# A change to a kernel

A Trainium2 kernel in raw Bass. Each change is traced through the code before it is run; then its result is given, and at the end why.

## The inputs

From the reference program:

~~~python
D_MODEL = 1024
BATCH = 1
SEQ = 256
DEPTH = 2
GRID_W = 64
CTX_LEN = 256
EPS = 1e-6
POOL_WINDOWS = (2, 4, 8, 16)
POOL_GROUPS = 4
POOL_GROUP_DIM = D_MODEL // 16
POOL_WIDTH = POOL_GROUPS * POOL_GROUP_DIM
SGU_CHUNK = 128
SGU_HEADS = 4
SGU_HEAD_DIM = D_MODEL // 16
SGU_WIDTH = SGU_HEADS * SGU_HEAD_DIM
NA_HEAD_DIM = 64
NA_HEADS = D_MODEL // 128
NA_WIDTH = NA_HEADS * NA_HEAD_DIM
NA_KH = 8
NA_KW = 16
ROPE_THETA = 10000.0
N_BRANCH = 3
D_FF = 4 * D_MODEL
P_END = POOL_WIDTH
U_END = P_END + SGU_WIDTH
VS_END = U_END + SGU_WIDTH
Q_END = VS_END + NA_WIDTH
K_END = Q_END + NA_WIDTH
V_END = K_END + NA_WIDTH
PROJ_COLS = V_END + N_BRANCH * D_MODEL
SPLIT_POINTS = (P_END, U_END, VS_END, Q_END, K_END, V_END)
N_MIXERS = 3
D_FF_2 = 4 * D_MODEL
NORM_EPS = 1e-6
ROPE_BASE = 10000.0
A_HEADS = 8
A_DQK = D_MODEL // (2 * A_HEADS)
A_DV = D_MODEL // A_HEADS
A_CHUNK = 128
A_IN = 2 * A_HEADS * A_DQK + A_HEADS * A_DV + D_MODEL + 4 * A_HEADS
SWA_HEADS = 16
def setup_inputs(seed=0):
    out = dict(first_inputs(seed))
    for name, value in second_inputs(seed + 1).items():
        if name != "x":
            out[name + "_2"] = value
    return out
def setup_inputs(seed=0):
    import zlib
    import numpy as np
    out = dict(_drawn_inputs(seed))
    spreads = {}
    factors = {'na_rpb': 7.042,
     'norm_mix_2': 6.592,
     'norm_ffn_2': 4.599,
     'mlstm_head_norm_2': 8.0,
     'swa_sink_2': 8.0,
     'final_norm_2': 2.797}
    for name, (base, spread) in spreads.items():
        noise = np.random.default_rng([zlib.crc32(name.encode()), seed]).standard_normal(out[name].shape)
        drawn = base * np.exp(spread * noise) if base else spread * noise
        out[name] = jnp.asarray(drawn.astype(out[name].dtype))
    for name, factor in factors.items():
        out[name] = (out[name] * factor).astype(out[name].dtype)
    return out
~~~

## The kernel

This version passes the check below. Parts that the changes do not touch are left out, as marked.

~~~python
from contextlib import ExitStack
import numpy as np
import concourse.bass as bass
from concourse import mybir
F32 = mybir.dt.float32
F32R = mybir.dt.float32r
ALU = mybir.AluOpType
ACT = mybir.ActivationFunctionType
AX_X = mybir.AxisListType.X
P = 128
D = 1024
KC = D // P
LAT = 256
CTX = 256
ALL = LAT + CTX
# ... lines 16 to 19 left out
HD = 64
QSCALE = HD ** -0.5
# ... lines 22 to 25 left out
SLOTS = 4
TILE = 2048
MH = 8
# ... lines 29 to 33 left out
V_FIN = V_N2 + 4 * KC
V_PS = V_FIN + 2 * KC
V_HN = V_PS + 4
V_GB = V_HN + MH
V_END = V_GB + 1
A_SGU, A_WP = 0, 512
A_ROPE, A_MASK = 768, 1280
A_SB, A_ROT = 1792, 1920
A_MF, A_LOG = 0, 1024
A_SIZE = 2048
def make_plan():
    phases = []
    hunits = []
    bank_of, nth = [], []
# ... lines 48 to 50 left out
        for _ in range(count):
# ... lines 52 to 57 left out
    def phase(kind, tiles=(), units=0, mods=(), per=1, at=None, splits=0, extra=None, banks=(0, 1, 2, 3), halves=(), **kw):
        ph = dict(kind=kind, norm=n["norm"], head=n["head"], x=n["x"], s=n["s"], u=n["u"], mu=n["mu"], **kw)
        mods = list(mods)
        steps = []
        for i, e in enumerate(tiles):
            st = dict(s=n["s"] if e is not None else None, u=n["u"], units=e or 0, mods=[], modu=None,
                      half=i in halves, extra=(extra or {}).get(i, ()))
            n["s"] += e is not None
            add_units((e or 0) + len(st["extra"]), banks)
            if at is None or i in at:
                st["mods"], mods = mods[:per], mods[per:]
                if any(half for _, _, half in st["mods"]):
                    st["modu"] = n["mu"]
                    n["mu"] += 1
            steps.append(st)
        assert not mods
        add_units(units, banks)
        n["x"] += splits
        ph.update(steps=steps, end=n["u"])
        if kind == "to_h":
            hunits[:] = [st["u"] + c for st in steps for c in range(st["units"])]
        if kind == "norm":
            ph["hunits"] = list(hunits)
            ph["squares"] = {0: "first", 5: "switch"}.get(n["norm"], "layer")
            ph["sq"], ph["sq7"] = n["sq"], n["sq7"]
            n["sq"] += ph["squares"] != "switch"
            n["sq7"] += ph["squares"] == "layer"
        phases.append(ph)
        return ph
# ... lines 87 to 92 left out
    for layer in range(4):
# ... lines 94 to 96 left out
        base = dict(layer=layer, block=block, l=l, cols=cols)
# ... lines 98 to 100 left out
        if block == 0:
# ... lines 102 to 108 left out
            phase("post", tiles=(2, 2, 2, 4, 4), splits=KC, mods=blocks(0, 6, 8) if l == 0 else (), heads=heads, **base)
            phase("to_h", tiles=(2,) * 4, src="y", gate=2, name="w_o", mods=blocks(0, 8, 10) if l == 0 else (), **base)
        elif l == 0:
            phase("m_in", tiles=(1,) + (2,) * 4 + (4,), halves=(0,), mods=blocks(2, 6, 8), at=range(1, 5), **base)
            phase("m_heads", tiles=(2, 4, 2, 4, 2, 4, 2), banks=(0, 1, 2), splits=KC, **base)
# ... lines 114 to 123 stand in the diff
            0: (blocks(0, 10, 12) + blocks(1, 0, 6), range(16), blocks(1, 6, 12) + blocks(2, 0, 2), range(16)),
            1: (blocks(2, 2, 4), range(0, 16, 4), blocks(2, 4, 6), range(1, 16, 4)),
            2: (blocks(2, 10, 12) + blocks(3, 0, 6), range(16), blocks(3, 6, 12), range(12)),
            3: ((), (), (), ())}[layer]
        phase("ff1", tiles=(2,) * 16, mods=in_ff1, at=at1, **base)
        phase("to_h", tiles=((0,) * 7 + (4,)) * 2, splits=16, mods=in_ff2, at=at2, src="ff", gate=5, name="ff2", **base)
# ... lines 130 to 133 left out
def build(nc, io):
    plan, bank_of, nth = make_plan()
    ctx = ExitStack()
    with ctx:
        def sb(name, shape, dtype=F32):
            return ctx.enter_context(nc.sbuf_tensor(name, shape, dtype))
        def sem(name):
            return ctx.enter_context(nc.semaphore(name))
# ... lines 142 to 147 left out
        m_h = sb("m_h", [P, KC, 512], F32R)
# ... lines 149 to 152 left out
        bias = sb("bias", [P, 2, 512])
# ... lines 154 to 161 left out
        aux = sb("aux", [P, A_SIZE])
# ... lines 163 to 175 left out
        rinv = sb("rinv", [P, 4, 2])
        lnst = sb("lnst", [P, 4, 4])
# ... lines 178 to 183 stand in the diff
        v_tm = big[:, 8:12, :]
        uT = big[:, 12:14, :]
        p_tm = big[:, 14:16, :].rearrange("p a n -> p (a n)").rearrange("p (t n) -> p t n", t=4)
        yT = work[:, 2:6, :].rearrange("p b (c n) -> p (b c) n", c=2)
        gate = big[:, 12:16, :]
# ... lines 189 to 204 left out
        sq_ = big[:, 0:8, 0:LAT]
        sk = big[:, 8:10, :]
        sv = big[:, 10:12, :].rearrange("p a n -> p (a n)").rearrange("p (t n) -> p t n", t=4)
# ... lines 208 to 227 left out
        s_aux = sem("tables_loaded")
        s_unit = sem("unit_done")
        s_free = [sem(f"bank_evacuated_{i}") for i in range(4)]
# ... lines 231 to 242 left out
        s_pool = sem("pool_step")
# ... lines 244 to 248 left out
        s_exp = sem("exp_done")
        s_prob = sem("probs_ready")
# ... lines 251 to 256 stand in the diff
        s_pv = sem("pv_done")
        s_o = sem("attn_out_ready")
# ... lines 259 to 288 left out
        s_out = sem("out_stored")
# ... lines 290 to 292 left out
        def view8(t):
            return t.rearrange("p (k n) -> p k n", k=8)
        def view4(t):
            return t.rearrange("p (k n) -> p k n", k=4)
        def query_tile(t):
            w, i, jj = io["swa_w_in_2"][0], t // 2, t % 2
            split_src.append([
                (lambda t, d=P * j + HD * half: view8(t)[:, :, d:d + HD],
                 rows(w[:, 512 * i + 256 * half + HD * (2 * jj + j):512 * i + 256 * half + HD * (2 * jj + j) + HD]))
                for half in range(2) for j in range(2)])
# ... lines 303 to 306 left out
        for ph in plan:
# ... lines 308 to 336 left out
                        whole(w, 1024 + 256 * i)
                    whole(w, 2048 + 256 * i)
# ... lines 339 to 349 stand in the diff
            elif ph["name"] == "ff2":
                w = io["w_ff2" if b == 0 else "ffn_w2_2"][l]
# ... lines 352 to 365 left out
        def push_mods(mods):
            for key in mods:
# ... lines 368 to 370 left out
                if key not in by_pe:
                    what, count = "mod", 1 + sum(x[0] == "mod" for x in stream)
                elif half:
                    what, count = "mod_pe_end", b + 1
                else:
                    what, count = "mod_pe", b // 2 + 1
# ... lines 377 to 383 left out
        for ph in plan:
# ... lines 385 to 392 left out
        for t, (_, _, parts) in enumerate(stream):
# ... lines 394 to 396 left out
        for ph in plan:
# ... lines 398 to 411 left out
        def wait_units(eng, n):
            for b in range(4):
                done = bank_of[:n].count(b)
                if done > 0:
                    eng.wait_ge(s_free[b], done)
        def wait_unit(eng, u):
            eng.wait_ge(s_free[bank_of[u]], nth[u] + 1)
        def segs(width):
            return [(0, slice(0, LAT))] + ([(1, slice(LAT, ALL))] if width == ALL else [])
        def rope_chunk(ph, c):
            if ph["block"] == 0:
                return (qT if c < 4 else kT)[:, c % 4, 0:LAT]
            return sq_[:, c, :] if c < 8 else sk[:, c - 8, 0:LAT]
        def head_parts(ph, i):
            kind, hh = ph["heads"][i]
            base, ch = HD * (hh % 2), hh // 2
            if kind == "lat":
                qs, ks, vs, nk = slice(0, LAT), slice(0, ALL), v_tm[:, 0:4, HD * hh:HD * hh + HD], ALL
            else:
# ... lines 431 to 438 stand in the diff
            hh = 8 * (u // 8) + (u // 2) % 4
            return t[:, hh:hh + 5:4]
# ... lines 441 to 458 left out
        before = None
        for ph in plan:
# ... lines 461 to 466 left out
        def mod_vectors(key):
            layer, b, _ = key
# ... lines 469 to 473 left out
        def _(sp):
# ... lines 475 to 477 left out
            def send(upto):
                for t in range(sent[0], upto):
                    if t >= SLOTS:
                        what, count, _ = stream[t - SLOTS]
# ... lines 482 to 534 left out
        AUX_LANDED = [112, 224, 240, 288]
        CONST = 32
        @block.tensor
        def _(pe):
            pe.wait_ge(s_vec, 48)
            def tile(st):
                pe.wait_ge(s_wl, 2 * st["s"] + 1)
                return w_h[:, st["s"] % 2, :], w_l[:, st["s"] % 2, :]
            def second_half(st):
                pe.wait_ge(s_wl, 2 * st["s"] + 2)
            def bank(u):
                if nth[u] > 0:
                    pe.wait_ge(s_free[bank_of[u]], nth[u])
                return PS[:, bank_of[u], :]
            def product(out, stat, mov, start, stop):
                kw = dict(skip_group_check=True)
                nc.tensor.matmul(out, stat[0], mov[0], start=start, stop=False, **kw)
                nc.tensor.matmul(out, stat[0], mov[1], start=False, stop=False, **kw)
                return nc.tensor.matmul(out, stat[1], mov[0], start=False, stop=stop, **kw)
            def fm(st, u, w, c, src, n, ks=range(KC), wait_input=None):
                out = bank(u)[:, 0:n]
                for k in ks:
                    if k == KC // 2:
                        second_half(st)
                    if wait_input is not None:
                        pe.wait_ge(s_xl, wait_input + k + 1)
                    mm = product(out, [view8(x)[:, k, c] for x in w], [x[:, 0:n] for x in src(k)],
                                 k == ks[0], k == ks[-1])
                mm.then_inc(s_unit, 1)
# ... lines 564 to 571 left out
            def first_tile(st, need, token_major=False, view=view8, width=None):
                w, n_units = tile(st), st["units"]
                n = width or cols
                outs = [bank(st["u"] + j) for j in range(n_units)]
                for k in range(KC):
# ... lines 577 to 579 left out
                    for j in range(n_units):
# ... lines 581 to 586 left out
                        if k == KC - 1:
                            mm.then_inc(s_unit, 1)
# ... lines 589 to 610 left out
            def from_a(k):
                return a_h[:, k, :], a_l[:, k, :]
            def from_m(k):
                return m_h[:, k, :], m_l[:, k, :]
            def from_y(k):
                return from_m(k) if k < 4 else from_a(k)
            def turned_unit(ph, c):
                if ph["block"] == 0:
                    return ph["steps"][3 + c // 2]["u"] + c % 2
# ... lines 620 to 626 stand in the diff
                                 ).then_inc(s_mms, 1)
            def small_unit(ph, u, what, i):
                if what == "rope":
                    wait_unit(pe, turned_unit(ph, i))
                    nc.tensor.matmul(bank(u)[:, 0:LAT], aux[:, A_ROT:A_ROT + P], rope_chunk(ph, i),
                                     start=True, stop=True).then_inc(s_unit, 1)
                elif what == "pool":
# ... lines 634 to 641 left out
                    mm.then_inc(s_unit, 1)
                elif what == "wp":
                    wait_unit(pe, ph["steps"][4]["u"] + 2 + i)
                    wp = aux[:, A_WP + P * i:A_WP + P * i + P]
                    nc.tensor.matmul(bank(u)[:, 0:cols], wp, pooled[:, i, 0:cols],
                                     start=True, stop=True).then_inc(s_unit, 1)
                else:
# ... lines 649 to 663 left out
                    mm.then_inc(s_unit, 1)
            for ph in plan:
# ... lines 666 to 695 left out
                    first_tile(ph["steps"][0], ph["x"] - KC, token_major=True)
# ... lines 697 to 710 left out
                    first_tile(ph["steps"][0], ph["x"] - KC)
# ... lines 712 to 716 left out
                elif kind in ("mix", "post"):
# ... lines 718 to 733 left out
                    def values(i, head0):
                        x = head0 + i
                        _, _, v, out_base, nk, _ = head_parts(ph, i)
# ... lines 737 to 760 left out
                    if kind == "mix":
                        steps = ph["steps"]
                        per = n // 4
                        def dense(j):
                            g, r = divmod(j, per)
                            if per == 4:
                                gates(steps[3 * g + r // 2], (r % 2,))
                            else:
                                gates(steps[3 * g + r], (0, 1))
                            if r == per - 1:
                                branches(steps[3 * g + 2])
# ... lines 772 to 775 left out
                        else:
                            wait_unit(pe, heads_in[7]["u"] + heads_in[7]["units"])
# ... lines 778 to 790 left out
                    else:
                        for i, st in enumerate(ph["steps"]):
                            if i < 3:
                                gates(st, (0, 1))
                                if i == 0:
                                    pe.wait_ge(s_o, ph["head"])
                            else:
                                w = tile(st)
                                for c in range(4):
                                    out = bank(st["u"] + c)[:, 0:cols]
                                    for k in range(4):
                                        if k == 2:
                                            second_half(st)
                                        mm = product(out, [view4(x)[:, k, P * c:P * c + P] for x in w],
                                                     [x[:, 0:cols] for x in from_m(4 + k)], k == 0, k == 3)
# ... lines 806 to 814 stand in the diff
                                if ks[0]:
                                    mean_square(MH - 1)
                                for k in ks:
                                    if k == KC // 2:
                                        second_half(st)
                                    pe.wait_ge(s_xl, ph["x"] - KC + k + 1)
                                    for c in range(2):
                                        out = PS[:, bank_of[st["u"] + c], 0:cols] if k else bank(st["u"] + c)[:, 0:cols]
                                        mm = product(out, [view8(x)[:, k, P * c:P * c + P] for x in w],
                                                     [x[:, 0:cols] for x in from_m(k)], k == 0, k == KC - 1)
                                        if k == KC - 1:
                                            mm.then_inc(s_unit, 1)
                            mod_unit(st)
# ... lines 828 to 834 stand in the diff
                        u = ph["steps"][8 * i + 7]["u"]
                        for kb in range(8):
# ... lines 837 to 840 left out
                            for c in range(4):
# ... lines 842 to 848 left out
                                if kb == 7:
                                    mm.then_inc(s_unit, 1)
# ... lines 851 to 864 left out
                    first_tile(ph["steps"][0], ph["x"] - KC, False, gate_view)
# ... lines 866 to 875 left out
                elif kind == "m_heads":
# ... lines 877 to 879 left out
                    def qk(b):
# ... lines 881 to 884 left out
                        base = HD * (hh % 2)
# ... lines 886 to 888 left out
                    def turn(b):
# ... lines 890 to 912 left out
                    def dense(b):
                        if piece(b) is None:
                            return
                        i, q = piece(b)
                        st = ph["steps"][i]
                        w = tile(st)
                        if i % 2:
                            tokm(st, st["u"] + q, w, q)
                        else:
                            j, half = divmod(q, 2)
                            uu = st["u"] + j
                            out = PS[:, bank_of[uu], :] if half else bank(uu)
                            if half:
                                second_half(st)
                            for k in range(4 * half, 4 * half + 4):
                                mm = product(out, [view8(x)[:, k, P * j:P * j + P] for x in w], from_a(k), k == 0, k == 7)
                            if half:
                                mm.then_inc(s_unit, 1)
# ... lines 931 to 943 left out
                elif kind == "s_in":
                    first_tile(ph["steps"][0], ph["x"] - KC, width=ALL)
                    for i, st in enumerate(ph["steps"][1:], 1):
                        w, u = tile(st), st["u"]
                        for j in range(st["units"]):
                            if i == 1:
# ... lines 950 to 956 stand in the diff
                elif kind == "s_heads":
# ... lines 958 to 965 stand in the diff
                                             sk[HD * a:HD * a + HD, ch // 4, :], start=True, stop=False,
                                             skip_group_check=True)
                        for a in range(2):
                            mm = nc.tensor.matmul(S[:, a, 0:LAT], ident_r, mask_r[:, qt, :], start=False, stop=True,
                                                  skip_group_check=True)
# ... lines 971 to 979 stand in the diff
                        pe.wait_ge(s_pta, x0 + 2 * p + 2)
                        if p:
                            pe.wait_ge(s_o, p0 + p)
# ... lines 983 to 1015 stand in the diff
            steps = [0]
# ... lines 1017 to 1020 left out
            def copy_unit(u, out, src_cols, func=ACT.Copy, m=P, **kw):
                act.wait_ge(s_unit, u + 1)
                nc.scalar.activation(out, PS[0:m, bank_of[u], src_cols], func, **kw).then_inc(s_free[bank_of[u]], 1)
# ... lines 1024 to 1027 left out
            def round_w(n):
                if n >= NSPLIT or n < rounded[0]:
                    return
                rounded[0] = n + 1
                raw = raw_slot(act, split_raw[n])
                if n >= 2:
                    act.wait_ge(*release[n - 2])
                for c in split_cols(n):
                    nc.scalar.activation(w_h[:, n % 2, c], raw[:, c], ACT.Copy).then_inc(s_wh, 1)
            def round_half(n, i):
                rounded[0] = n + i
                raw = raw_slot(act, split_raw[n])
                act.wait_ge(*release[n - 2])
                c = split_cols(n)[i]
                nc.scalar.activation(w_h[:, n % 2, c], raw[:, c], ACT.Copy).then_inc(s_wh, 1)
# ... lines 1043 to 1064 left out
            for ph in plan:
# ... lines 1066 to 1070 left out
                elif kind == "norm":
# ... lines 1072 to 1080 left out
                    for k in range(KC):
                        act.wait_ge(s_nrm, KC * n0 + k + 1)
                        if ph["final"]:
                            nc.scalar.activation(h[:, k, 0:LAT], nrm[:, k % 2, 0:LAT], ACT.Copy,
                                                 scale=vec[:, V_FIN + KC * b + k:V_FIN + KC * b + k + 1]
# ... lines 1086 to 1126 left out
                    tiles, per, y0 = ph["steps"], n // 4, KC * ph["l"]
# ... lines 1128 to 1225 left out
                elif kind == "m_heads":
                    def decay(b):
# ... lines 1228 to 1232 left out
                        for d in range(2):
                            now = tm[:, 0, qt, hh, d:d + 1]
                            ins = nc.scalar.activation(x[:, d, 0:LAT], x[:, d, 0:LAT], ACT.Exp, bias=now)
                            if qt < 2:
                                ins = nc.scalar.activation(x[:, d, LAT:ALL], decay_rows[hh % 2][:, d, LAT:ALL], ACT.Exp,
                                                           bias=now)
                        ins.then_inc(s_A, 1)
                    def scale(b):
# ... lines 1241 to 1243 left out
                    def turned(b):
# ... lines 1245 to 1303 left out
                elif kind == "s_in":
                    for i, st, u in steps_of(ph):
                        for j in range(2 if i >= 2 else 0):
                            copy_unit(u + j, sq_[:, 2 * (i - 2) + j, :], slice(0, LAT), scale=QSCALE)
                elif kind == "s_heads":
                    x0, p0 = ph["head"], ph["head"]
                    def pair_exps(v):
                        act.wait_ge(s_nm, x0 + v + 1)
# ... lines 1312 to 1318 stand in the diff
                        p, qt = v // 2, v % 2
                        act.wait_ge(s_tr, x0 + v + 1)
# ... lines 1321 to 1340 stand in the diff
            dve.wait_ge(s_vec, 48)
            steps = [0]
# ... lines 1343 to 1347 left out
            def copy_unit(u, out, src_cols):
                dve.wait_ge(s_unit, u + 1)
                V.tensor_copy(out, PS[:, bank_of[u], src_cols]).then_inc(s_free[bank_of[u]], 1)
            split = [0]
            def split_w(n):
                if n >= NSPLIT or n < split[0]:
                    return
                split[0] = n + 1
                for i, c in enumerate(split_cols(n)):
                    dve.wait_ge(s_wh, 2 * n + i + 1)
                    if n >= 2:
                        dve.wait_ge(*release[n - 2])
                    V.tensor_tensor(w_l[:, n % 2, c], ring[:, split_raw[n] % SLOTS, c],
                                    w_h[:, n % 2, c].bitcast(F32), ALU.subtract).then_inc(s_wl, 1)
            def split_half(n, i):
                split[0] = n + i
                c = split_cols(n)[i]
                dve.wait_ge(s_wh, 2 * n + i + 1)
                V.tensor_tensor(w_l[:, n % 2, c], ring[:, split_raw[n] % SLOTS, c],
                                w_h[:, n % 2, c].bitcast(F32), ALU.subtract).then_inc(s_wl, 1)
# ... lines 1368 to 1391 left out
            def mod_columns(st):
                if st["modu"] is None:
                    return
                layer, b, _ = st["mods"][-1]
# ... lines 1396 to 1426 left out
            def rest_x(n, lo, x, hi):
                dve.wait_ge(s_xh, n + 1)
                V.tensor_tensor(lo, x, hi.bitcast(F32), ALU.subtract).then_inc(s_xl, 1)
            def rotate(ph, u, c):
# ... lines 1431 to 1436 left out
                x, tmp = tiles_of(rope_chunk(ph, c)), pt[:, 1, 0, 0:2, :]
                dve.wait_ge(s_unit, u + 1)
                V.tensor_tensor(tmp, tiles_of(PS[:, bank_of[u], 0:LAT]), sin, ALU.mult)
# ... lines 1440 to 1445 stand in the diff
                    wait_unit(dve, ph["steps"][2]["u"] + tt)
                x = vs_tm[:, 0:nt, :]
                total, var, inv = (lnst[:, j, 0:nt] for j in range(3))
                sq = pt[:, 0, :, :, :].rearrange("p a b n -> p (a b n)").rearrange("p (t n) -> p t n", t=4)[:, 0:nt, :]
                step(V.tensor_reduce(total, x, AX_X, ALU.add))
# ... lines 1451 to 1454 left out
                V.tensor_scalar(var, var, 1.0 / 256, None, ALU.mult).then_inc(s_lnv, 1)
                dve.wait_ge(s_lns, ph["l"] + 1)
                V.tensor_tensor(x, x, inv.unsqueeze(2).broadcast_to([P, nt, 256]), ALU.mult).then_inc(s_sgu, 1)
            def small_unit(ph, u, what, c):
                if what == "rope":
                    rotate(ph, u, c)
                elif what == "pool":
                    copy_unit(u, pooled[:, c, 0:cols], slice(0, cols))
                elif what == "wp":
                    dve.wait_ge(s_unit, u + 1)
                    v = V_PS + 2 * ph["l"] + c
                    src, hi = PS[:, bank_of[u], 0:cols], m_h[:, c, 0:cols]
                    step(V.tensor_scalar(hi, src, vec[:, v:v + 1], None, ALU.mult))
                    V.scalar_tensor_tensor(out=m_l[:, c, 0:cols], in0=src, scalar=vec[:, v:v + 1],
                                           in1=hi.bitcast(F32), op0=ALU.mult, op1=ALU.subtract
                                           ).then_inc(s_free[bank_of[u]], 1)
                else:
                    dve.wait_ge(s_unit, u + 1)
                    x, hi = uT[:, c, 0:cols], m_h[:, 2 + c, 0:cols]
                    step(V.tensor_tensor(x, PS[:, bank_of[u], 0:cols], x, ALU.mult))
                    step(V.tensor_copy(hi, x))
                    V.tensor_tensor(m_l[:, 2 + c, 0:cols], x, hi.bitcast(F32), ALU.subtract
                                    ).then_inc(s_free[bank_of[u]], 1)
            for b in range(2):
# ... lines 1479 to 1481 left out
                V.tensor_tensor(x, x, vec[:, c0:c0 + 2 * KC], ALU.mult).then_inc(s_silu, 1)
            dve.wait_ge(s_silu, 2)
            for ph in plan:
# ... lines 1485 to 1543 left out
                    tiles, per = ph["steps"], n // 4
# ... lines 1545 to 1708 left out
                elif kind == "m_heads":
# ... lines 1710 to 1724 left out
                    for b in range(n):
# ... lines 1726 to 1729 left out
                        x0, x1 = mbuf(b)[:, 0, 0:nk], mbuf(b)[:, 1, 0:nk]
# ... lines 1731 to 1763 left out
                elif kind == "s_in":
                    for i, st, u in steps_of(ph):
                        for j in range(st["units"] if i < 2 else 0):
                            if i == 0:
                                copy_unit(u + j, sk[:, j, :], slice(0, 512))
                            else:
                                copy_unit(u + j, sv[:, j, :], slice(0, 256))
                        if i == 0:
                            dve.wait_ge(s_aux, AUX_LANDED[3])
                            V.tensor_scalar(nsink[:, :], sink[:, :], -1.0, None, ALU.mult)
                            V.tensor_copy(ident_r, ident[:, :])
# ... lines 1775 to 1781 stand in the diff
                        m = nmax[:, v % 4, :]
                        dve.wait_ge(s_sc, x0 + v + 1)
                        step(V.tensor_reduce(m, PS[:, set_banks(v), :], AX_X, ALU.max))
                        step(V.scalar_tensor_tensor(out=m, in0=m, scalar=-1.0, in1=pair_sinks(nsink, v),
                                                    op0=ALU.mult, op1=ALU.min))
                        V.tensor_tensor(esink[:, v % 4, :], m, pair_sinks(sink, v), ALU.add).then_inc(s_nm, 1)
                    def pair_inverse(v):
                        r = rsum[:, v % 4, :]
                        dve.wait_ge(s_exp, x0 + v + 1)
# ... lines 1791 to 1793 left out
                        for a in range(2):
                            y = probs(v)[:, a, :]
                            ins = V.tensor_scalar(y, y, rinv[:, v % 4, a:a + 1], None, ALU.mult)
# ... lines 1797 to 1821 stand in the diff
            pool.wait_ge(s_const, CONST)
            steps = [0]
            squared = []
            def square(ph, k):
                if ph["squares"] == "switch":
# ... lines 1827 to 1830 left out
                    nc.gpsimd.tensor_tensor(sqb[:, k % 2, 0:LAT], x, x, ALU.mult).then_inc(s_sqlat, 1)
# ... lines 1832 to 1839 left out
            def add_square(k, c, last=None):
                x = h[:, k, c]
                if k == 0:
                    steps[0] += 1
                    nc.gpsimd.tensor_tensor(ssum[:, c], x, x, ALU.mult).then_inc(s_pool, 1)
                    return
                steps[0] += 1
                nc.gpsimd.tensor_tensor(sqb[:, k % 2, c], x, x, ALU.mult).then_inc(s_pool, 1)
                pool.wait_ge(s_pool, steps[0])
                ins = nc.gpsimd.tensor_tensor(ssum[:, c], ssum[:, c], sqb[:, k % 2, c], ALU.add)
                if last is None:
                    steps[0] += 1
                    ins.then_inc(s_pool, 1)
                else:
                    ins.then_inc(last, 1)
            def rest_hidden(ph, g):
                x0 = ph["x"]
                cols = ph["cols"]
                pool.wait_ge(s_xh, x0 + g + 1)
                if g:
                    pool.wait_ge(*hidden_free(ph, g))
                hi, lo = (x[:, :, 0:cols] for x in hidden_pair(g))
                nc.gpsimd.tensor_tensor(lo, hid[:, 4 * (g % 8):4 * (g % 8) + 4, 0:cols],
                                        hi.bitcast(F32), ALU.subtract).then_inc(s_xl, 1)
            for ph in plan:
# ... lines 1865 to 1889 left out
                elif kind == "mix":
                    n = len(ph["heads"])
                    lat0, per = n - 8, n // 4
                    def mask_bias(i):
                        hh = ph["heads"][i][1]
                        if i >= lat0 + 2:
                            pool.wait_ge(s_nm, ph["head"] + i - 1)
# ... lines 1897 to 1905 left out
                    def add_sgu(c):
                        wait_unit(pool, ph["steps"][3 * (c // 2) + 2]["u"] + 2 * (c % 2) + 1)
                        y = yT[:, c, 0:cols]
                        nc.gpsimd.tensor_tensor(y, y, gate[:, 2 + c % 2, 0:cols], ALU.add).then_inc(s_ys, 1)
                    pool.wait_ge(s_mcsum, ph["mu"])
                    pool.wait_ge(s_aux, AUX_LANDED[ph["layer"]])
# ... lines 1912 to 1920 left out
                elif kind == "post":
                    for c in range(4):
                        wait_unit(pool, ph["steps"][3]["u"] + c)
# ... lines 1924 to 1929 stand in the diff
                        hh, qt = b // 4, b % 4
                        c0 = 0 if qt < 2 else LAT
# ... lines 1932 to 1935 left out
                        nc.gpsimd.tensor_tensor(mbuf(b)[:, :, 0:LAT], decay_rows[hh % 2][:, :, c0:c0 + LAT],
                                                mask[:, :, qt % 2, :], ALU.add).then_inc(s_D, 1)
# ... lines 1938 to 1945 left out
                    pool.wait_ge(s_aux, AUX_LANDED[2])
# ... lines 1947 to 1955 left out
def shape_constants():
# ... lines 1957 to 1960 left out
    for base in (0, HD):
        for j in range(HD // 2):
            lo, hi = base + 2 * j, base + 2 * j + 1
            rot[hi, 0, lo] = -1.0
            rot[lo, 0, hi] = 1.0
            lo, hi = base + j, base + j + HD // 2
# ... lines 1967 to 1987 left out
    for g, w in enumerate((2, 4, 8, 16)):
        lo, hi = np.clip(t - w // 2, 0, LAT), np.clip(t + w - w // 2, 0, LAT)
# ... lines 1990 to 2038 left out
~~~

## The check

Each version is built for the chip and then run in the instruction-level simulator with its race detector on. The run must end, and the outputs must be finite and agree with the reference within bounds. A version can fail by a data race, a semaphore race, a deadlock, NaN or inf, wrong values, a read of memory that it has not written, or a refusal by the build. The simulator fills memory that was never written with NaN and refuses most reads of bytes that still belong to an earlier tile. The race detector takes semaphore waits and drains, with what follows from them, as order. Queue order serves between TensorE's matmuls and transposes, except in the row-tile case below; on another engine it does not order a compute instruction's write after an earlier compute instruction's read, whatever the distance. It also counts as data races, when nothing orders them, two engines on one PSUM bank and 32-partition quadrant, reads included; two matmuls from different row tiles of one tiling mode into one bank and quadrant; and two Pool instructions in which different Q7 cores both read or both write the same 16 partitions, the cores being counted from each operand's start partition. A wait on an engine's compute instruction covers its earlier compute instructions. Most reads of SBUF or PSUM bytes last written under another tensor's name are refused, padding included.

## Change 1, to the kernel above

~~~diff
--- before.py
+++ after.py
@@ -114,10 +114,12 @@
             phase("to_h", tiles=(2,) * 4, src="m", gate=2, name="m_out", mods=blocks(2, 8, 10), **base)
         else:
             turns = lambda *cs: tuple(("rope", c) for c in cs)
-            phase("s_in", tiles=(2, 4, 2, 2), extra={1: turns(8, 9), 3: turns(0, 1, 2, 3)}, **base)
-            phase("s_heads", tiles=(2, 2), extra={0: turns(4, 5), 1: turns(6, 7)}, banks=(0,), **base)
+            phase("s_in", tiles=(2, 4, 2, 2, 2), extra={2: turns(8, 9), 3: turns(0, 1), 4: turns(2, 3)}, **base)
+            phase("s_heads", tiles=(2,), extra={0: turns(4, 5, 6, 7)}, banks=(0,), **base)
             n["head"] += 8
-            phase("to_h", tiles=(2,) * 4, src="attn", gate=2, name="s_out", **base)
+            k = n["turn"] % 4
+            phase("to_h", tiles=(2,) * 4, src="attn", gate=2, name="s_out",
+                  banks=tuple((2, 3, 0, 1)[(j - k) % 4] for j in range(4)), **base)
         phase("norm", final=False, which=1, width=cols, splits=KC, **base)
         n["norm"] += 1
         in_ff1, at1, in_ff2, at2 = {
@@ -178,6 +180,7 @@
         tm = sb("tm", [P, 2, 4, MH, 2])
         den = sb("den", [P, 2, 2, 2])
         acc = bias
+        turned = bias[:, :, 0:LAT]
         PS = ctx.enter_context(nc.psum_tensor("PS", [P, 8, 512], F32))
         qT = big[:, 0:4, :]
         kT = big[:, 4:8, :]
@@ -251,6 +254,7 @@
         s_rinv = sem("inverse_sums_ready")
         s_probd = sem("second_probs_ready")
         s_masked = sem("mask_rounded")
+        s_rot = sem("rotated")
         s_tr = sem("transposed")
         s_pta = sem("probsT_by_act")
         s_ptd = sem("probsT_by_dve")
@@ -339,11 +343,10 @@
             elif kind == "s_in":
                 for i in range(2):
                     whole(io["swa_w_in_2"][0], 1024 + 256 * i)
-                for t in range(2):
+                for t in range(3):
                     query_tile(t)
             elif kind == "s_heads":
-                for t in range(2, 4):
-                    query_tile(t)
+                query_tile(3)
             elif kind == "ff1":
                 for i in range(16):
                     whole(io["w_ff1" if b == 0 else "ffn_w1_2"][l], 256 * i)
@@ -431,8 +434,10 @@
                 qs, ks, vs, nk = slice(LAT, ALL), slice(LAT, ALL), v_tm[:, 2:4, HD * hh:HD * hh + HD], CTX
             out = [x[base:base + HD, 4 + ch, qs] for x in (m_h, m_l)]
             return qT[base:base + HD, ch, qs], kT[base:base + HD, ch, ks], vs, base, nk, out
+        def rotation(c):
+            return c + 2 if c < 8 else c - 8
         def set_banks(u):
-            return slice(1 + 2 * (u % 3), 3 + 2 * (u % 3))
+            return slice(6, 8) if u % 2 == 0 else slice(2, 4)
         def probs(u):
             return work[:, u % 3, :].rearrange("p (a n) -> p a n", a=2)
         def pair_sinks(t, u):
@@ -620,7 +625,7 @@
                 s_in = plan[plan.index(ph) - 1] if ph["kind"] == "s_heads" else ph
                 if c >= 8:
                     return s_in["steps"][0]["u"] + c % 2
-                return (s_in["steps"][2 + c // 2] if c < 4 else ph["steps"][c // 2 - 2])["u"] + c % 2
+                return (s_in["steps"][2 + c // 2] if c < 6 else ph["steps"][0])["u"] + c % 2
             def mean_square(hh):
                 pe.wait_ge(s_msq, hh + 1)
                 nc.tensor.matmul(PS[:, 6 + hh % 2, :], mean_head, spare[:, hh % 2, :], start=True, stop=True
@@ -806,9 +811,9 @@
                                     mm.then_inc(s_unit, 1)
                             mod_unit(st)
                 elif kind == "to_h" and ph["src"] != "ff":
-                    if ph["src"] == "attn":
-                        pe.wait_ge(s_o, ph["head"])
                     for i, st in enumerate(ph["steps"]):
+                        if ph["src"] == "attn" and i == 0:
+                            continue
                         w = tile(st)
                         if ph["src"] == "m" and i == 0:
                             for ks in (range(0, 6), range(6, 8)):
@@ -828,7 +833,7 @@
                             continue
                         for c in range(2):
                             fm(st, st["u"] + c, w, slice(P * c, P * c + P), dict(m=from_m, y=from_y, attn=from_m)[ph["src"]], cols,
-                               wait_input=ph["x"] - KC if i == 0 and ph["src"] != "attn" else None)
+                               wait_input=ph["x"] - KC if i == 0 else None)
                         mod_unit(st)
                 elif kind == "to_h":
                     for i in range(2):
@@ -950,7 +955,7 @@
                                 tokm(st, u + j, w, j)
                             else:
                                 fm(st, u + j, w, slice(P * j, P * j + P), from_a, LAT)
-                        if i == 1:
+                        if i == 2:
                             pe.wait_ge(s_aux, AUX_LANDED[3])
                         for e, (what, j) in enumerate(st["extra"]):
                             small_unit(ph, u + st["units"] + e, what, j)
@@ -958,8 +963,9 @@
                     x0, p0 = ph["head"], ph["head"]
                     def pair_scores(v):
                         ch, qt = v // 2, v % 2
-                        if v >= 3:
-                            pe.wait_ge(s_pta, x0 + v - 2)
+                        pe.wait_ge(s_rot, ch + 3)
+                        if v >= 2:
+                            pe.wait_ge(s_exp, x0 + v - 1)
                         S = PS[:, set_banks(v), :]
                         for a in range(2):
                             nc.tensor.matmul(S[:, a, :], sq_[HD * a:HD * a + HD, ch, P * qt:P * qt + P],
@@ -971,9 +977,11 @@
                         mm.then_inc(s_sc, 1)
                     def pair_turn(v):
                         pe.wait_ge(s_probd, v + 1)
+                        if v:
+                            pe.wait_ge(s_pta, x0 + v)
                         for a in range(2):
                             for k in range(4):
-                                mm = nc.tensor.transpose(PS[:, 1 + 2 * (v % 3) + a, P * k:P * k + P],
+                                mm = nc.tensor.transpose(PS[:, 4 + a, P * k:P * k + P],
                                                          probs(v)[:, a, P * k:P * k + P], ident[:, :])
                         mm.then_inc(s_tr, 1)
                     def pair_values(p):
@@ -983,33 +991,48 @@
                         for k in range(4):
                             for a in range(2):
                                 kv = 2 * (p // 4) + a
-                                mm = nc.tensor.matmul(PS[HD * a:HD * a + HD, 7, 0:LAT], sv[:, k, HD * kv:HD * kv + HD],
+                                mm = nc.tensor.matmul(PS[HD * a:HD * a + HD, 1, 0:LAT], sv[:, k, HD * kv:HD * kv + HD],
                                                       probsT[p % 2][:, a, k, :], start=(k == 0), stop=(k == 3),
                                                       skip_group_check=True)
                         mm.then_inc(s_pv, 1)
                     def dense(v):
-                        if v >= 8:
-                            return
-                        st = ph["steps"][v // 4]
-                        j = v % 4
-                        if j < 2:
-                            fm(st, st["u"] + j, tile(st), slice(P * j, P * j + P), from_a, LAT)
-                        else:
-                            small_unit(ph, st["u"] + j, *st["extra"][j - 2])
-                    wait_units(pe, u)
+                        st = ph["steps"][0]
+                        if v < 2:
+                            fm(st, st["u"] + v, tile(st), slice(P * v, P * v + P), from_a, LAT)
+                        elif v < 6:
+                            small_unit(ph, st["u"] + v, *st["extra"][v - 2])
+                    def first_out(ks):
+                        st = plan[plan.index(ph) + 1]["steps"][0]
+                        w = tile(st)
+                        for k in ks:
+                            if k == KC // 2:
+                                second_half(st)
+                            pe.wait_ge(s_o, p0 + k + 1)
+                            for c in range(2):
+                                out = PS[:, bank_of[st["u"] + c], 0:LAT] if k else bank(st["u"] + c)[:, 0:LAT]
+                                mm = product(out, [view8(x)[:, k, P * c:P * c + P] for x in w],
+                                             [x[:, 0:LAT] for x in from_m(k)], k == 0, k == KC - 1)
+                                if k == KC - 1:
+                                    mm.then_inc(s_unit, 1)
                     pe.wait_ge(s_masked, 1)
                     pair_scores(0)
+                    dense(0)
+                    wait_units(pe, u)
                     pair_scores(1)
+                    dense(1)
                     for v in range(16):
-                        dense(v)
+                        if v >= 2:
+                            dense(v)
+                        if v + 2 < 16:
+                            pair_scores(v + 2)
                         if v % 2 == 0 and v:
                             pair_values(v // 2 - 1)
-                        if v + 2 < 16:
-                            if (v + 2) % 4 == 0 and v + 2 >= 8:
-                                wait_unit(pe, ph["steps"][(v + 2) // 4 - 2]["u"] + 3)
-                            pair_scores(v + 2)
+                        if v == 15:
+                            first_out(range(0, 6))
                         pair_turn(v)
+                    first_out(range(6, 7))
                     pair_values(7)
+                    first_out(range(7, 8))
         @block.scalar
         def _(act):
             act.wait_ge(s_vec, 48)
@@ -1312,7 +1335,7 @@
                         if v >= 3:
                             act.wait_ge(s_tr, x0 + v - 2)
                         for a in range(2):
-                            nc.scalar.activation(probs(v)[:, a, :], PS[:, 1 + 2 * (v % 3) + a, :], ACT.Exp,
+                            nc.scalar.activation(probs(v)[:, a, :], PS[:, set_banks(v), :][:, a, :], ACT.Exp,
                                                  bias=nmax[:, v % 4, a:a + 1], accum_out=rsum[:, v % 4, a:a + 1])
                         nc.scalar.activation(esink[:, v % 4, :], esink[:, v % 4, :], ACT.Exp).then_inc(s_exp, 1)
                     def pair_turned(v):
@@ -1321,20 +1344,21 @@
                         if p >= 2:
                             act.wait_ge(s_pv, p0 + p - 1)
                         nc.scalar.activation(probsT[p % 2][:, :, :, P * qt:P * qt + P],
-                                             PS[:, set_banks(v), :].rearrange("p a (k n) -> p a k n", k=4), ACT.Copy
+                                             PS[:, 4:6, :].rearrange("p a (k n) -> p a k n", k=4), ACT.Copy
                                              ).then_inc(s_pta, 1)
-                    round_w(ph["s"] + 1)
                     pair_exps(0)
                     for v in range(16):
+                        if v < 2:
+                            st = ph["steps"][0]
+                            copy_unit(st["u"] + v, sq_[:, 6 + v, :], slice(0, LAT), scale=QSCALE)
                         if v:
                             pair_turned(v - 1)
                         if v + 1 < 16:
                             pair_exps(v + 1)
-                        if v < 8 and v % 4 < 2:
-                            st = ph["steps"][v // 4]
-                            copy_unit(st["u"] + v % 4, sq_[:, 4 + 2 * (v // 4) + v % 4, :], slice(0, LAT), scale=QSCALE)
-                        if v in (2, 6):
-                            round_w(ph["s"] + 2 + v // 4)
+                        if v in (3, 5):
+                            round_half(ph["s"] + 1, v // 4)
+                        if v in (7, 9):
+                            round_half(ph["s"] + 2, v // 8)
                     pair_turned(15)
         @block.vector
         def _(dve):
@@ -1440,6 +1464,12 @@
                 step(V.tensor_tensor(x, x, cos, ALU.mult))
                 V.tensor_tensor(x, x, tmp, ALU.add).then_inc(s_free[bank_of[u]], 1)
                 wait_unit(dve, u)
+            def sine_part(u, r):
+                dve.wait_ge(s_unit, u + 1)
+                if r >= 2:
+                    dve.wait_ge(s_rot, r - 1)
+                V.tensor_tensor(turned[:, r % 2, :], PS[:, bank_of[u], 0:LAT], aux[:, A_ROPE + LAT:A_ROPE + 2 * LAT],
+                                ALU.mult).then_inc(s_free[bank_of[u]], 1)
             def normed_gate_input(ph):
                 nt = ph["cols"] // P
                 for tt in range(nt):
@@ -1775,7 +1805,7 @@
                             V.tensor_copy(mask_r, aux[:, A_MASK:A_MASK + 512].rearrange("p (q n) -> p q n", q=2)
                                           ).then_inc(s_masked, 1)
                         for e, (what, c) in enumerate(st["extra"]):
-                            small_unit(ph, u + st["units"] + e, what, c)
+                            sine_part(u + st["units"] + e, rotation(c))
                 elif kind == "s_heads":
                     x0, p0 = ph["head"], ph["head"]
                     def pair_max(v):
@@ -1797,25 +1827,26 @@
                         ins.then_inc(s_probd, 1)
                     def pair_out(p):
                         dve.wait_ge(s_pv, p0 + p + 1)
-                        src, hi = PS[:, 7, 0:LAT], m_h[:, p, 0:LAT]
+                        src, hi = PS[:, 1, 0:LAT], m_h[:, p, 0:LAT]
                         step(V.tensor_copy(hi, src))
                         V.tensor_tensor(m_l[:, p, 0:LAT], src, hi.bitcast(F32), ALU.subtract).then_inc(s_o, 1)
-                    split_w(ph["s"] + 1)
                     pair_max(0)
                     pair_max(1)
                     pair_inverse(0)
                     for v in range(16):
-                        if v % 2 == 0 and v:
-                            pair_out(v // 2 - 1)
+                        if 2 <= v < 6:
+                            st = ph["steps"][0]
+                            sine_part(st["u"] + v, rotation(st["extra"][v - 2][1]))
                         if v + 2 < 16:
                             pair_max(v + 2)
                         if v + 1 < 16:
                             pair_inverse(v + 1)
-                        if v < 8 and v % 4 >= 2:
-                            st = ph["steps"][v // 4]
-                            small_unit(ph, st["u"] + v % 4, *st["extra"][v % 4 - 2])
-                        if v in (3, 7):
-                            split_w(ph["s"] + 2 + v // 4)
+                        if v % 2 == 0 and v:
+                            pair_out(v // 2 - 1)
+                        if v in (4, 6):
+                            split_half(ph["s"] + 1, v // 2 - 2)
+                        if v in (8, 10):
+                            split_half(ph["s"] + 2, v // 2 - 4)
                     pair_out(7)
         @block.gpsimd
         def _(pool):
@@ -1924,6 +1955,16 @@
                         pool.wait_ge(s_ys, KC * ph["l"] + c + 1)
                         y = yT[:, c, 0:cols]
                         nc.gpsimd.tensor_tensor(y, y, gate_a[:, c, 0:cols], ALU.add).then_inc(s_y03, 1)
+                elif kind in ("s_in", "s_heads"):
+                    pool.wait_ge(s_aux, AUX_LANDED[3])
+                    for st in ph["steps"]:
+                        for e, (_, c) in enumerate(st["extra"]):
+                            r, x = rotation(c), rope_chunk(ph, c)
+                            wait_unit(pool, st["u"] + st["units"] + e)
+                            steps[0] += 1
+                            nc.gpsimd.tensor_tensor(x, x, aux[:, A_ROPE:A_ROPE + LAT], ALU.mult).then_inc(s_pool, 1)
+                            pool.wait_ge(s_pool, steps[0])
+                            nc.gpsimd.tensor_tensor(x, x, turned[:, r % 2, :], ALU.add).then_inc(s_rot, 1)
                 elif kind == "m_heads":
                     mask = aux[:, A_MF:A_MF + 1024].rearrange("p (d q n) -> p d q n", d=2, q=2)
                     def args(b):
~~~

### Trace

1. The hunks in order.
 - Plan: `s_in` gains a fifth tile, and its rope extras move to steps 2, 3 and 4. `s_heads` keeps one tile with four extras on bank 0. `to_h` takes a rotated `banks` tuple starting with (2, 3).
 - `turned` is a new view of `bias`, `[:, :, 0:LAT]`; `s_rot` is a new semaphore.
 - Weight stream: three query tiles in `s_in`, one in `s_heads`.
 - `rotation(c)` is new. `set_banks` becomes 6-7 for even units and 2-3 for odd ones.
 - `turned_unit` now splits at c < 6.
 - The `to_h` attn step 0 leaves `to_h`, with its `s_o` wait.
 - `s_in` waits for the aux tables at step 2.
 - PE `s_heads`: scores wait on `s_rot` and `s_exp`; transposes go to banks 4-5; values go to bank 1; `first_out` is added.
 - ACT reads the new banks and rounds weights by halves. DVE gets `sine_part`, a new order of calls and `split_half`. Pool gets the cosine multiply and the add.

2. Rotation indices. `rotation` gives c=8→0, 9→1, 0→2, up to 7→9. The extras are issued as 8, 9 | 0, 1 | 2, 3 | 4, 5, 6, 7, so r runs 0 to 9 in order. Pool adds one to `s_rot` per rotation, so r done means `s_rot` = r+1. Scores wait `s_rot >= ch + 3`: for v=0, ch=0 and r=2 gives 3; for v=8, ch=4 and r=6 gives 7; for v=15, ch=7 and r=9 gives 10. Keys r=0 and 1 are covered as earlier ones. The counts agree.

3. Is `turned` overwritten before Pool reads it? `sine_part` waits `s_rot >= r - 1` for r ≥ 2, which is rotation r−2, the last user of slot r % 2. Pool waits `wait_unit(pool, ...)`, the `s_free` increment carried by that DVE write. Both directions are closed. The earlier use of `bias` as mask bias or `acc` lies in omitted lines.

4. Does Pool rewrite x while TensorE still reads it? The rope matmul increments `s_unit`, DVE waits for that, and its `s_free` increment releases Pool. The ACT copy into x precedes the matmul through `wait_unit(pe, turned_unit(...))`. Pool's own multiply and add are separated by `s_pool`. The operands are all SBUF, which suits Pool, since the Trainium skill's PSUM page bars Pool from PSUM. `sine_part` reads one PSUM operand, which DVE may do. This is ordered.

5. Is there a cycle at the start? PE runs `pair_scores(0)`, `dense(0)`, `wait_units`, `pair_scores(1)`, `dense(1)`. ACT runs `pair_exps(0)`, then copies unit 0 out of bank 0. DVE runs `pair_max(0)`, which needs `s_sc` = x0+1 only. `dense(1)` waits for bank 0, freed by the ACT copy at v=0. At v=2 PE issues `dense(2)`, and DVE takes it in `sine_part` at its own v=2. `pair_scores(8)`, issued at v=6, needs r=6, whose unit is `dense(2)`. Nothing printed closes a loop.

6. Score bank reuse in the middle. `pair_scores(8)` writes banks 6-7 and waits `s_exp >= x0 + 7`, which is exp 6, the last ACT reader of 6-7. `pair_exps(6)` itself waited `s_nm` for `pair_max(6)`, so the DVE read is covered as well. `pair_turn(v)` on banks 4-5 waits `s_pta >= x0 + v`, the copy of v−1. `pair_values(p)` on bank 1 waits `s_o >= p0 + p`, the read of p−1. All hold.

7. Last trip: which banks does `first_out` use? The tuple gives entry k the value 2, so, with `turn` indexing `banks` as the expression implies (the body of `add_units` is left out), `to_h`'s first two units land on banks 2 and 3. `set_banks(15)` is also `slice(2, 4)`, since 15 is odd. The question is whether exp 15 has finished reading them when `first_out(range(0, 6))` issues at v=15, ahead of `pair_turn(15)`.

8. The waits PE has taken in its trips v=14 and v=15, one by one.
 - `pair_turn(14)`: `s_probd >= 15`, which is `pair_inverse(14)`, behind `s_exp` = x0+15, so exp 14. Its other wait, `s_pta >= x0 + 14`, is the copy of 13.
 - `pair_values(6)`: `s_pta >= x0 + 14` and `s_o >= p0 + 6`.
 - `first_out`: `tile(st)` and `second_half` wait `s_wl`, whose halves for `ph["s"] + 1` were split at DVE v=4 and v=6. `bank(...)` waits `s_free` up to `nth`, units evacuated before the heads began. `s_o >= p0 + k + 1` reaches p0+6 at k=5, which is `pair_out(5)` at DVE v=12.
 
 None of these reaches `s_exp` = x0+16.

9. Where does ACT stand? At its v=14 it runs `pair_turned(13)`, giving `s_pta` = x0+14, and only then `pair_exps(15)`, whose two activations read `PS[:, set_banks(15), :][:, a, :]`. The increment that releases PE therefore comes before exp 15 in ACT's queue. `pair_max(15)` on DVE is covered, since it precedes `pair_inverse(14)`. The ACT read is not. The first wait that would cover it is `s_probd >= 16` in `pair_turn(15)`, which follows `first_out`. The k=0 matmul with `start=True` thus overwrites banks 2-3 with exp 15 unordered. The Trainium skill's PSUM page says the hardware neither arbitrates nor stalls here: a TensorE write against a ScalarE read of one bank and quadrant is a collision, and the reader mostly gets wrong data.

10. The remaining places. The partial sum in banks 2-3 then stays open across `pair_turn(15)` (banks 4-5) and `pair_values(7)` (bank 1), so its accumulation bits are not cleared by them. `pair_out(6)` runs at DVE v=14 and `pair_out(7)` after the loop, each reachable before the matching `s_o` wait at k=6 and k=7. No deadlock appears there.

11. Weighing. The missing order between exp 15's reads and the first `to_h` matmuls holds on every schedule, because no chain of waits joins them. A wrong value could follow from it, but the detector meets the unordered pair first. The forecast is a data race on PSUM banks 2 and 3.

Verdict before the run: it fails with a data race (chance of passing: 6 in 100).

### Result

The version failed with a data race.

~~~text
PsumBankConflict: PSUM bank conflict (core 0): PE WRITE(PS) and the earlier Activation READ(PS) both use PSUM bank 2, partitions 0-31, and nothing orders them: the earlier instruction is Activation instruction #1124 and engine PE is only synchronized with Activation instructions through #1123.
Prior Instruction I-16925 : ACT Activation wait:S[transposed]>=37 out=[dt.float32@work_set:[[6144, 128], [1, 512]], dt.float32@rsum_set+6:[[8, 128], [1, 1]]] in=[dt.float32@PS_set+1024:[[4096, 128], [1, 512]], dt.float32@nmax_set+6:[[8, 128], [1, 1]], 1, 0] func=ActivationFunctionType.Exp 
Current Instruction I-12664 :  PE Matmult wait:S[bank_evacuated_2]>=100 out=[dt.float32@PS_set+1024:[[4096, 128], [1, 256]]] in=[dt.float32r@m_h_set:[[4096, 128], [1, 256]], dt.float32r@w_h_set+2048:[[4096, 128], [1, 128]]] start_tensor_calc=True stop_tensor_calc=False tile_size=(128, 128) tile_position=(0, 0) 
~~~

## Trying a fix

Step 9 found this. PE `Matmult` I-12664 is `first_out`'s k=0 write to bank 2; Activation #1124 is exp 15's a=0 read, whose `transposed` wait is 37. PE is ordered only through #1123. A wait for `s_exp` at x0+16 before `first_out` covers both banks.

~~~diff
--- before.py
+++ after.py
@@ -1029,4 +1029,5 @@
                             pair_values(v // 2 - 1)
                         if v == 15:
+                            pe.wait_ge(s_exp, x0 + 16)
                             first_out(range(0, 6))
                         pair_turn(v)
~~~

The new wait orders both exp 15 activations, and through `s_nm` the `pair_max(15)` read, before banks 2 and 3 are overwritten. Exp 15 needs only `pair_turn(12)` and `pair_max(15)`, while `pair_turned(13)` ahead of it needs `pair_turn(13)`; PE has issued all of them, so no cycle arises. Count x0+16 is the phase's last. The remaining risk is a second fault in the later `to_h` or norm, whose lines are largely left out. Chance of passing: 86 in 100.

The patched version passed the check.

The pass confirms that the wait closes the race and no other error appears in the simulator; the patched version was not run on a chip. It cures the fault, and the change stays whole. It gives up the overlap of exp 15 with the start of `first_out`. Issuing `first_out(range(0, 6))` after `pair_turn(15)` would also order the reads, through `s_probd >= 16`; that version was not run. The forecast's "PE has issued all of them" is false of `pair_max(15)`: that is DVE's, and PE issued `pair_scores(15)`.

## Why change 1 failed

A matmul may write a PSUM bank and 32-partition quadrant only when waits and drains, directly or through what follows from them, order it after the earlier accesses there by other engines. That rule comes from the check, and the Trainium skill's PSUM page agrees: two engines on one bank and quadrant collide, unarbitrated.

In the passing kernel the first `to_h` units ran behind `pe.wait_ge(s_o, ph["head"])`, which follows `pair_out(7)` and so every copy and exp of the heads. The change removed that wait. On a chip the reader could mostly get wrong data.

The trace in hindsight. The forecast was right. Steps 7 to 9 decided it.

Step 4 is false in "The ACT copy into x precedes the matmul" for c = 8 and 9: there DVE writes `sk` by `copy_unit(u + j, sk[:, j, :], slice(0, 512))`. The order through `turned_unit` still holds.

Step 7 rested on the omitted body of `add_units`; the message confirms bank 2 for the first unit. Step 3 left the earlier use of `bias` to omitted lines; the patched version's pass closes that in the simulator only. The same pass settles, there too, the loop question of step 5 and the open sum of step 10.

To carry over. When a matmul is moved earlier, check that no other engine still has an access pending in the banks and quadrants of its output, or that the waits taken before it cover the last such access.
